# A change to a kernel

A Trainium2 kernel in Tile for eight cores. Each change is traced through the code before it is run; then its result is given, and at the end why.

## The inputs

From the reference program:

~~~python
D_MODEL = 1024
BATCH = 1
SEQ = 256
DEPTH = 1
N_ATTN_HEADS = 8
HEAD_DIM = 64
ATTN_WIDTH = N_ATTN_HEADS * HEAD_DIM
ROT_DIM = HEAD_DIM // 4
ROPE_THETA = 500000.0
MOBA_BLOCK = 256
MOBA_TOP_K = 3
Q_CHUNK = 64
SSM_WIDTH = D_MODEL // 2
SSM_GROUP = 16
N_SSM_GROUPS = SSM_WIDTH // SSM_GROUP
SSM_STATE = 64
DT_MIN = 1e-3
DT_MAX = 1e-1
D_FF = 2816
CONV_WIDTH = 3
IN_WIDTH = 3 * ATTN_WIDTH + SSM_WIDTH + 2 * D_MODEL
LN_EPS = 1e-5
DEEPNORM_ALPHA = (2.0 * DEPTH) ** 0.25
DEEPNORM_BETA = (8.0 * DEPTH) ** -0.25
NEG_INF = -1e30
kernel_name = 'moba_s5_gated_hybrid_deepnorm_block'
~~~

The reference program's inputs, by name, type and shape, before any split over the cores:

~~~text
x: bfloat16 [1, 256, 1024]
w_in: bfloat16 [1, 1024, 4096]
w_attn_proj: bfloat16 [1, 512, 1024]
ssm_a_re: bfloat16 [1, 32, 64]
ssm_a_im: bfloat16 [1, 32, 64]
ssm_log_dt: bfloat16 [1, 32]
ssm_b_re: bfloat16 [1, 32, 64, 16]
ssm_b_im: bfloat16 [1, 32, 64, 16]
ssm_c_re: bfloat16 [1, 32, 16, 64]
ssm_c_im: bfloat16 [1, 32, 16, 64]
ssm_d: bfloat16 [1, 32, 16]
w_glu: bfloat16 [1, 512, 512]
w_ssm_proj: bfloat16 [1, 512, 1024]
w_out: bfloat16 [1, 1024, 1024]
ln1_g: bfloat16 [1, 1024]
ln1_b: bfloat16 [1, 1024]
w_up: bfloat16 [1, 1024, 5632]
conv_w: bfloat16 [1, 3, 5632]
conv_b: bfloat16 [1, 5632]
w_down: bfloat16 [1, 2816, 1024]
ln2_g: bfloat16 [1, 1024]
ln2_b: bfloat16 [1, 1024]
~~~

## The kernel

This version passes the check below. Parts that the changes do not touch are left out, as marked.

~~~python
import math
import ml_dtypes
import numpy as np
from concourse import bass, mybir
AX = ("core_a", "core_b", "hbm")
BF = mybir.dt.bfloat16
F32 = mybir.dt.float32
I32 = mybir.dt.int32
ACT = mybir.ActivationFunctionType
ALU = mybir.AluOpType
XAX = mybir.AxisListType.X
GROUPS = [list(range(8))]
ALPHA = 2.0 ** 0.25
EPS = 1e-5
L = 4
NCH = 256 // L
NKV = L + 1 + NCH
PIECES = [(0, 8), (8, 8), (16, 6)]
TWO_PI = 2.0 * math.pi
PI_SAFE = 3.1415925
C_COS, C_SIN = 0, 64
NCF = 128
def input_shard_spec():
    return {
        "w_attn_proj": (None, None, AX),
# ... lines 26 to 36 left out
    }
def _const_tables():
    cf = np.zeros((128, NCF), np.float32)
    inv = 500000.0 ** (-np.arange(0, 16, 2, dtype=np.float32) / np.float32(16))
# ... lines 41 to 45 left out
    cb = np.zeros((128, 512), np.float32)
# ... lines 47 to 52 left out
def kernel(tc, ins, outs):
    nc = tc.nc
    V, S, G, T, SP = nc.vector, nc.scalar, nc.gpsimd, nc.tensor, nc.sync
    cf_np, cb_np = _const_tables()
    cf_d = nc.inline_tensor(cf_np, name="const_f32")
    cb_d = nc.inline_tensor(cb_np, name="const_bf16")
    ENG = mybir.EngineType
# ... lines 60 to 64 left out
    ):
        def sb(name, shape, dt=BF):
            return P.tile(shape, dt, name=name, tag=name)
        def ptr(name, shape):
            return PT.tile(shape, BF, name=name, tag="pt")
        def pmm(name, shape=(128, 512)):
            return PM.tile(list(shape), F32, name=name, tag="pm")
        def exchange(parts, behind=()):
            with tc.collective(replica_groups=GROUPS, shared_outs=[p[0] for p in parts], sems=len(parts)) as cc:
                incs = [
                    cc.remote_dma_broadcast_einops(o, i, remote_sem=s, repeat=pat, **({"sizes": {"p": 16}} if "j" in pat else {}))
                    for (o, i, pat), s in zip(parts, cc.sems)
                ]
                for tile_ in behind:
                    G.memset(tile_, 0.0)
                for (o, i, pat), s, inc in zip(parts, cc.sems, incs):
                    cc.wait_inc(s, inc, acquire=[o])
        def w_in_rows(ap, h):
            return ap.rearrange("(q j) n -> q j n", j=8)[:, 4 * h:4 * h + 4, :]
        ones = sb("ones", [128, 512])
# ... lines 85 to 94 left out
        V.tensor_tensor_scan(kv[:, L + 1:], stp[:, 0, :], stp[:, 1, :], -float(L), ALU.mult, ALU.add)
        warm = sb("warm", [1, 8], F32)
        xs = sb("xs", [128, 2, 1024])
        ldt = sb("ldt", [128, 2])
        are = sb("are", [128, 2])
        aim = sb("aim", [128, 2])
        bre = sb("bre", [128, 2, 2, 16])
        cri = sb("cri", [64, 2, 64])
        dsk = sb("dsk", [64, 1])
        ldv = ins["ssm_log_dt"][0].rearrange("(t g) -> g t", g=2)
        cb = sb("cb", [128, 512])
        SP.dma_start(out=xs[:, 0, :], in_=ins["x"][0][0:128, :])
        SP.dma_start(out=are[:], in_=ins["ssm_a_re"][0].flatten().rearrange("(t q) -> q t", q=128))
        SP.dma_start(out=xs[:, 1, :], in_=ins["x"][0][128:256, :])
        S.dma_start(out=ldt[0:64, :], in_=ldv[0].partition_broadcast(64))
        S.activation(warm[:, 0:1], ones[0:1, 0:1], ACT.Exp)
        G.dma_start(out=aim[:], in_=ins["ssm_a_im"][0].flatten().rearrange("(t q) -> q t", q=128))
        G.dma_start(out=ldt[64:128, :], in_=ldv[1].partition_broadcast(64))
        G.dma_start(out=cb[:, 0:128], in_=cb_d[:, 0:128])
        cf = sb("cf", [128, NCF], F32)
        G.dma_start(out=cf[:], in_=cf_d[:, :])
        for c, nm in enumerate(("ssm_b_re", "ssm_b_im")):
            S.dma_start(out=bre[:, c], in_=ins[nm][0].rearrange("(t g) p h -> (g p) t h", g=2))
        for c, nm in enumerate(("ssm_c_re", "ssm_c_im")):
            G.dma_start(out=cri[:, c], in_=ins[nm][0].rearrange("g h p -> (g h) p"))
        G.dma_start(out=dsk[:], in_=ins["ssm_d"][0].rearrange("g h -> (g h)").unsqueeze(1))
        G.dma_start(out=cb[:, 128:512], in_=cb_d[:, 128:512])
        wbd = sb("wbd", [128, 2, 2, L, 64])
        G.memset(wbd[:], 0.0)
        cpbd = sb("cpbd", [128, 2, 2, L + 1, 64])
        G.memset(cpbd[:], 0.0)
        gbw = sb("gbw", [128, 2, 352])
        gb_bc = sb("gb_bc", [128, 2, 1024])
        nms = sb("nms", [128, 2, 4, 32])
        ub = sb("ub", [128, 3, 2, 258])
        G.memset(ub[:, :, :, 0:2], 0.0)
        pid = SP.partition_id()
        w_in = ins["w_in"][0]
        wqkv = sb("wqkv", [128, 8, 3, 64])
        wu = sb("wu", [128, 8, 64])
        def load_win(dst, col, n):
            SP.dma_start(out=dst, in_=w_in[:, bass.ds(pid * n + col, n)].rearrange("(q j) n -> q j n", j=8))
        load_win(wqkv[:, :, 0, :], 0, 64)
        load_win(wqkv[:, :, 1, :], 512, 64)
        load_win(wu[:], 1536, 64)
        load_win(wqkv[:, :, 2, :], 1024, 64)
        wg = sb("wg", [128, 8, 2, 128])
        for i in range(2):
            load_win(wg[:, :, i, :], 2048 + 1024 * i, 128)
        wa = sb("wa", [128, 4, 128])
        SP.dma_start(out=wa[:], in_=ins["w_attn_proj"][0].rearrange("(q j) n -> q j n", j=4))
        wglu = sb("wglu", [128, 4, 512])
        SP.dma_start(out=wglu[:], in_=ins["w_glu"][0].rearrange("(q j) n -> q j n", j=4))
        ws = sb("ws", [128, 4, 128])
        SP.dma_start(out=ws[:], in_=ins["w_ssm_proj"][0].rearrange("(q j) n -> q j n", j=4))
        xo = sb("xo", [128, 2, 128])
        SP.dma_start(out=xo[:], in_=ins["x"][0][:, bass.ds(pid * 128, 128)].rearrange("(a p) n -> p a n", p=128))
        wout = sb("wout", [128, 8, 128])
        SP.dma_start(out=wout[:], in_=ins["w_out"][0].rearrange("(q j) n -> q j n", j=8))
        lnc = sb("lnc", [128, 1])
        gb2 = sb("gb2", [128, 2, 8])
        cwr = sb("cwr", [8, 352])
        rows = sb("rows", [128, 3, 128])
        SP.dma_start(out=lnc[:], in_=ins["ln1_g"][0][bass.ds(pid * 128, 128)].unsqueeze(1))
        for i, nm in enumerate(("ln1_g", "ln1_b")):
            SP.dma_start(out=gb2[:, i, :], in_=ins[nm][0].rearrange("(q j) -> q j", j=8))
        for i in range(2):
            SP.dma_start(out=cwr[3 * i:3 * i + 3, :], in_=ins["conv_w"][0][:, bass.ds(pid * 352 + 2816 * i, 352)])
            SP.dma_start(out=cwr[6 + i:7 + i, :], in_=ins["conv_b"][:, bass.ds(pid * 352 + 2816 * i, 352)])
        wup = sb("wup", [128, 8, 2, 352])
        wdn = [sb("wdn%d" % t, [128, J, 128]) for t, (j0, J) in enumerate(PIECES)]
        wdv = ins["w_down"][0].rearrange("(r f) n -> r f n", r=8)
        def load_up(i, h):
            SP.dma_start(
                out=wup[:, 4 * h:4 * h + 4, i, :],
                in_=w_in_rows(ins["w_up"][0][:, bass.ds(pid * 352 + 2816 * i, 352)], h),
            )
        ident = cb[:, 0:128]
        mask = cb[:, 128:256]
        cosv = cf[:, C_COS:C_COS + 64].rearrange("p (a i r) -> p a i r", a=2, i=2)
        sinv = cf[:, C_SIN:C_SIN + 64].rearrange("p (a i r) -> p a i r", a=2, i=2)
        pf = pmm("pf")
        def keep_clock(n):
            for _ in range(n):
                T.matmul(pf[:], lhsT=ones[:, 0:128], rhs=ones[:], start=True, stop=True)
        keep_clock(5)
        dt_t = sb("dt_t", [128, 2], F32)
        S.activation(dt_t[:], ldt[:], ACT.Exp)
        den = sb("den", [128, 4, 2], F32)
        th = sb("th", [128, 2], F32)
        ar = sb("ar", [128, 2], F32)
        V.tensor_mul(ar[:], are[:], dt_t[:])
        V.tensor_mul(th[:], aim[:], dt_t[:])
        magk = sb("magk", [128, 2, L + 1], F32)
        V.tensor_mul(magk[:], kv[:, 0:L + 1].unsqueeze(1).to_broadcast([128, 2, L + 1]), ar[:].unsqueeze(2).to_broadcast([128, 2, L + 1]))
        angt = sb("angt", [128, 2, NKV], F32)
        V.tensor_mul(angt[:], kv.unsqueeze(1).to_broadcast([128, 2, NKV]), th[:].unsqueeze(2).to_broadcast([128, 2, NKV]))
        mag = sb("mag", [128, 2, L + 1], F32)
        S.activation(mag[:], magk[:], ACT.Exp)
        S.activation(warm[:, 1:2], mag[0:1, 0, 0:1], ACT.Sin)
        qi = sb("qi", [128, 2, NKV], I32)
# ... lines 196 to 203 left out
        V.reciprocal(den[:, 3], den[:, 2])
        xT = sb("xT", [128, 2, 8, 128])
        xsv = xs[:].rearrange("p a (q j) -> p a j q", j=8)
        def x_transpose(a):
            ptx = ptr("pxt", [128, 8, 128])
            for j in range(8):
                T.transpose(ptx[:, j, :], xsv[:, a, j, :], ident)
            return ptx
        ptx0 = x_transpose(0)
        rr1 = sb("rr1", [128, 2, NKV], F32)
        V.scalar_tensor_tensor(rr1[:], sarg[:, 0], -1.0, sarg[:, 0], ALU.mult, ALU.max)
        V.tensor_scalar(sarg[:, 1], rr1[:], -1.0, math.pi / 2, ALU.mult, ALU.add)
        V.tensor_copy(xT[:, 0], ptx0[:])
        ptx1 = x_transpose(1)
        keep_clock(3)
        cri2 = sb("cri2", [64, 2, 2, 64])
        V.tensor_copy(cri2[:], cri[:].unsqueeze(2).to_broadcast([64, 2, 2, 64]))
        sc = sb("sc", [128, 2, 2, NKV], F32)
        S.activation(sc[:], sarg[:], ACT.Sin)
        S.copy(xT[:, 1], ptx1[:])
        pw = sb("pw", [128, 2, 2, L + 1], F32)
        V.tensor_mul(pw[:, 0], mag[:], sc[:, 1, :, 0:L + 1])
        V.tensor_mul(pw[:, 1], mag[:], sc[:, 0, :, 0:L + 1])
        S.activation(warm[:, 2:3], sc[0:1, 0, 0, 0:1], ACT.Exp)
        nn = sb("nn", [128, 2, 2], F32)
        V.tensor_scalar(nn[:, 0], pw[:, 0, :, 1], -1.0, None, ALU.add)
        V.tensor_copy(nn[:, 1], pw[:, 1, :, 1])
        zz = sb("zz", [128, 2, 2, 2], F32)
        V.tensor_mul(zz[:, 0], nn[:], are[:].unsqueeze(1).to_broadcast([128, 2, 2]))
        V.tensor_mul(zz[:, 1], nn[:], aim[:].unsqueeze(1).to_broadcast([128, 2, 2]))
        z0 = sb("z0", [128, 2, 2], F32)
        V.tensor_add(z0[:, 0], zz[:, 0, 0], zz[:, 1, 1])
# ... lines 236 to 246 left out
        sh = [128, 2, L, 16]
        def pb(c):
            return pz[:, c].unsqueeze(3).to_broadcast(sh)
        def bbc(c):
            return bre[:, c].unsqueeze(2).to_broadcast(sh)
        pq = pmm("pq", (128, 2, 2, 64))
        for a in range(2):
            for j in range(8):
                T.matmul(pq[:, a], lhsT=xT[:, a, j, :], rhs=wqkv[:, j, 0:2, :], start=j == 0, stop=j == 7)
        pct = ptr("pct", [128, 2, 64])
        for c in range(2):
            T.transpose(pct[:, c, :], cri2[:, c], cb[0:64, 0:64])
        cTc = sb("cTc", [128, 2, 2, 16])
        for t in range(2):
            for g2 in range(2):
                g = 2 * t + g2
                S.copy(cTc[64 * g2:64 * g2 + 64, :, t, :], pct[64 * g2:64 * g2 + 64, :, 16 * g:16 * g + 16])
        qk = sb("qk", [128, 2, 2, 64])
        rot = sb("rot", [128, 2, 2, 2, 16], F32)
        pu = pmm("pu", (64, 256))
        for j in range(8):
            T.matmul(pu[:], lhsT=wu[:, j, :], rhs=xT[:, :, j, :], start=j == 0, stop=j == 7)
        uT = sb("uT", [128, 256])
        G.tensor_mul(w4[:, 2], pb(0), bbc(1))
        V.tensor_mul(w4[:, 0], pb(0), bbc(0))
        V.tensor_mul(w4[:, 1], pb(1), bbc(1))
        V.tensor_mul(w4[:, 3], pb(1), bbc(0))
        V.tensor_sub(wk[:, :, 0], w4[:, 0], w4[:, 1])
        V.scalar_tensor_tensor(wk[:, :, 1], w4[:, 2], -1.0, w4[:, 3], ALU.mult, ALU.subtract)
        S.copy(qk[:, :, :, 16:64], pq[:, :, :, 16:64])
        V.tensor_mul(rot[:, 0], pq[:, :, :, 0:16], cosv)
        V.tensor_mul(rot[:, 1], pq[:, :, :, 0:16], sinv)
        for t in range(2):
            for g2 in range(2):
                g = 2 * t + g2
                o_, i_ = wbd[64 * g2:64 * g2 + 64, t, :, :, 16 * g:16 * g + 16], wk[64 * g2:64 * g2 + 64, t]
                if t == 0:
                    V.tensor_copy(o_, i_)
                else:
                    S.copy(o_, i_)
        V.tensor_sub(qk[:, :, :, 0:8], rot[:, 0, :, :, 0:8], rot[:, 1, :, :, 8:16])
        V.tensor_add(qk[:, :, :, 8:16], rot[:, 1, :, :, 0:8], rot[:, 0, :, :, 8:16])
        S.copy(uT[0:64, :], pu[:])
        S.copy(uT[64:128, 1:256], pu[:, 0:255])
        dgd = sb("dgd", [64, 64])
        G.tensor_mul(dgd[:], cb[0:64, 0:64], dsk[:, 0:1].to_broadcast([64, 64]))
        cp4 = sb("cp4", [128, 4, 2, L + 1, 16], F32)
        cpc = sb("cpc", [128, 2, 2, L + 1, 16])
        shc = [128, 2, L + 1, 16]
        for n, (c, d) in enumerate(((0, 0), (1, 1), (0, 1), (1, 0))):
            G.tensor_mul(cp4[:, n], cTc[:, c].unsqueeze(2).to_broadcast(shc), pw[:, d].unsqueeze(3).to_broadcast(shc))
        G.tensor_sub(cpc[:, 0], cp4[:, 0], cp4[:, 1])
        G.tensor_add(cpc[:, 1], cp4[:, 2], cp4[:, 3])
        for t in range(2):
            for g2 in range(2):
                g = 2 * t + g2
                G.tensor_copy(cpbd[64 * g2:64 * g2 + 64, :, t, :, 16 * g:16 * g + 16], cpc[64 * g2:64 * g2 + 64, :, t])
        d0 = sb("d0", [128, 2, 2, NCH], F32)
        for c in range(2):
            G.tensor_copy(d0[:, c], mag[:, :, L:L + 1].to_broadcast([128, 2, NCH]))
        G.memset(d0[:, :, :, 0:1], 0.0)
        for w in (gbw, nms):
            G.memset(w[:], 0.0)
        pqt = ptr("pqt", [64, 2, 256])
        for i in range(2):
            for a in range(2):
                T.transpose(pqt[:, i, a * 128:(a + 1) * 128], qk[:, a, i, :], ident)
        qkT = sb("qkT", [64, 2, 256])
        V.tensor_copy(qkT[:], pqt[:])
        pwt = [ptr("pwt", [128, 2, 2, 128]), PM.tile([128, 2, 2, 128], BF, name="pwt1", tag="pm")]
        wT = sb("wT", [128, 2, 2, 2, 128])
        for t in range(2):
            for c in range(2):
                for m in range(L // 2):
                    T.transpose(pwt[t][:, c, m, :], wbd[:, t, c, 2 * m:2 * m + 2, :], ident)
        V.tensor_copy(wT[:, 0], pwt[0][:])
        S.copy(wT[:, 1], pwt[1][:])
        pS = [pmm("pS", (128, 256)) for a in range(2)]
        T.matmul(pS[0][:, 0:128], lhsT=ident, rhs=mask, start=True, stop=False)
        T.matmul(pS[0][:, 0:128], lhsT=qkT[:, 0, 0:128], rhs=qkT[:, 1, 0:128], start=False, stop=True)
        T.matmul(pS[1][:], lhsT=qkT[:, 0, 128:256], rhs=qkT[:, 1, :], start=True, stop=False)
        T.matmul(pS[1][:, 128:256], lhsT=ident, rhs=mask, start=False, stop=True)
        mx = sb("mx", [128, 2], F32)
        nmx = sb("nmx", [128, 2], F32)
        V.reduce_max(mx[:, 0:1], pS[0][:, 0:128], XAX)
        V.reduce_max(mx[:, 1:2], pS[1][:], XAX)
        V.tensor_scalar(nmx[:], mx[:], -0.125, None, ALU.mult)
        pr = sb("pr", [128, 2, 256])
        sm = sb("sm", [128, 2], F32)
        S.activation(pr[:, 0, 0:128], pS[0][:, 0:128], ACT.Exp, bias=nmx[:, 0:1], scale=0.125, accum_out=sm[:, 0:1])
        S.activation(pr[:, 1, :], pS[1][:], ACT.Exp, bias=nmx[:, 1:2], scale=0.125, accum_out=sm[:, 1:2])
        pe = pmm("pe", (128, 2, 2, NCH))
        uTv = uT[:].rearrange("p (j s) -> p s j", s=L)
        for c in range(2):
            for t in range(2):
                for m in range(L // 2):
                    T.matmul(pe[:, c, t, :], lhsT=wT[:, t, c, m, :], rhs=uTv[:, L - 1 - 2 * m, :], start=m == 0, stop=m == L // 2 - 1)
        cos4 = sc[:, 1, :, L + 1:].unsqueeze(1).to_broadcast([128, 2, 2, NCH])
        sin4 = sc[:, 0, :, L + 1:].unsqueeze(1).to_broadcast([128, 2, 2, NCH])
        mm1 = sb("mm1", [128, 2, 2, NCH], F32)
        mm2 = sb("mm2", [128, 2, 2, NCH], F32)
        V.tensor_mul(mm1[:], pe[:], cos4)
        V.tensor_mul(mm2[:], pe[:], sin4)
        ff = sb("ff", [128, 2, 2, NCH], F32)
        V.tensor_sub(ff[:, 0], mm1[:, 0], mm2[:, 1])
        V.tensor_add(ff[:, 1], mm1[:, 1], mm2[:, 0])
        gg = sb("gg", [128, 2, 2, NCH], F32)
        V.tensor_tensor_scan(
            gg[:].rearrange("p a b c -> p (a b c)"), d0[:].rearrange("p a b c -> p (a b c)"),
            ff[:].rearrange("p a b c -> p (a b c)"), 0.0, ALU.mult, ALU.add,
        )
        rs = sb("rs", [128, 2], F32)
        V.reciprocal(rs[:], sm[:])
        pn = sb("pn", [128, 2, 256])
        V.tensor_scalar(pn[:, 0, 0:128], pr[:, 0, 0:128], rs[:, 0:1], None, ALU.mult)
        V.tensor_scalar(pn[:, 1, :], pr[:, 1, :], rs[:, 1:2], None, ALU.mult)
        pv = pmm("pv", (128, 2, 64))
        for a in range(2):
            for j in range(8):
                T.matmul(pv[:, a], lhsT=xT[:, a, j, :], rhs=wqkv[:, j, 2, :], start=j == 0, stop=j == 7)
        vt = sb("vt", [128, 2, 64])
        S.copy(vt[:], pv[:])
        S.activation(warm[:, 3:4], sm[0:1, 1:2], ACT.Gelu_apprx_tanh)
        pg = [pmm("pg", (128, 256)) for i in range(2)]
        def gate_proj(i, j0=0, j1=8):
            for j in range(j0, j1):
                T.matmul(pg[i][:], lhsT=wg[:, j, i, :], rhs=xT[:, :, j, :], start=j == 0, stop=j == 7)
        gate_proj(0)
        gate_proj(1, 0, 2)
        ppt = ptr("ppt", [128, 3, 128])
        T.transpose(ppt[:, 0, :], pn[:, 0, 0:128], ident)
        T.transpose(ppt[:, 1, :], pn[:, 1, 0:128], ident)
        T.transpose(ppt[:, 2, :], pn[:, 1, 128:256], ident)
        pnT = sb("pnT", [128, 3, 128])
        S.copy(pnT[:], ppt[:])
        pk = pmm("pk", (64, L, 64))
        for k in range(L):
            n = 0
            for t in range(2):
                for c in range(2):
                    T.matmul(pk[:, k, :], lhsT=wbd[:, t, c, k, :], rhs=cpbd[:, c, t, 0, :], start=n == 0, stop=n == 3)
                    n += 1
        kT = sb("kT", [64, L, 64])
        S.copy(kT[:], pk[:])
        mm3 = sb("mm3", [128, 2, 2, NCH], F32)
        mm4 = sb("mm4", [128, 2, 2, NCH], F32)
        V.tensor_mul(mm3[:], gg[:], cos4)
        V.tensor_mul(mm4[:], gg[:], sin4)
        hh = sb("hh", [128, 2, 2, NCH])
        V.tensor_add(hh[:, 0], mm3[:, 0], mm4[:, 1])
        V.tensor_sub(hh[:, 1], mm3[:, 1], mm4[:, 0])
        pa = pmm("pa", (64, 256))
        T.matmul(pa[:, 0:128], lhsT=vt[:, 0, :], rhs=pnT[:, 0, :], start=True, stop=True)
        T.matmul(pa[:, 128:256], lhsT=vt[:, 0, :], rhs=pnT[:, 1, :], start=True, stop=False)
        T.matmul(pa[:, 128:256], lhsT=vt[:, 1, :], rhs=pnT[:, 2, :], start=False, stop=True)
        aT = sb("aT", [64, 256])
        S.copy(aT[:], pa[:])
        py = pmm("py", (64, NCH, L))
        uTj = uT[0:64, :].rearrange("p (j s) -> p j s", s=L)
        T.matmul(py[:], lhsT=dgd[:], rhs=uTj, start=True, stop=False)
        for k in range(L):
            T.matmul(py[:, :, k:L], lhsT=kT[:, k, :], rhs=uTj[:, :, 0:L - k], start=False, stop=False)
        n = 0
        for s in range(L):
            for c in range(2):
                for t in range(2):
                    n += 1
                    T.matmul(py[:, 1:NCH, s], lhsT=cpbd[:, c, t, s + 1, :], rhs=hh[:, c, t, 0:NCH - 1], start=False, stop=n == 4 * L)
        yT = sb("yT", [64, 2, 128])
        for a in range(2):
            S.activation(yT[:, a, :], py[:].rearrange("p j s -> p (j s)")[:, a * 128:(a + 1) * 128], ACT.Gelu_apprx_tanh)
        ag = sb("ag", [128, 4, 256])
        yg = sb("yg", [128, 2, 4, 128])
        P4 = "R (p j) f -> S (R p) j f"
        exchange([(ag[:], aT[:], P4), (yg[:, 0], yT[:, 0, :], P4), (yg[:, 1], yT[:, 1, :], P4)], behind=[wup[0:1, 0:1, 0, 0:1]])
        load_up(0, 0)
        load_up(0, 1)
        load_up(1, 0)
        load_up(1, 1)
        gate_proj(1, 2, 8)
        tg = sb("tg", [128, 2, 256], F32)
        ga = sb("ga", [128, 2, 256], F32)
        for i, c in ((0, 0.5), (1, 0.25)):
            S.activation(tg[:, i], pg[i][:], ACT.Tanh, scale=0.5)
            V.tensor_scalar(ga[:, i], tg[:, i], c, c, ALU.mult, ALU.add)
        lncf = sb("lncf", [128, 1], F32)
        V.tensor_copy(lncf[:], lnc[:])
        identf = sb("identf", [128, 128], F32)
        V.tensor_copy(identf[:], ident)
        pA = pmm("pA", (128, 256))
        for j in range(4):
            T.matmul(pA[:], lhsT=wa[:, j, :], rhs=ag[:, j, :], start=j == 0, stop=j == 3)
# ... lines 439 to 443 left out
        pzs = [pmm("pz", (128, 2, 128)) for ii in range(4)]
        def glu_half(ii, a):
            for j in range(4):
                T.matmul(pzs[ii][:, a, :], lhsT=wgluv[:, j, ii, :], rhs=yg[:, a, j, :], start=j == 0, stop=j == 3)
        def glu(ii, a=slice(0, 2)):
            S.activation(tz[:, ii, a], pzs[ii][:, a], ACT.Tanh, scale=0.5)
            V.tensor_mul(s2[:, ii, a], tz[:, ii, a], yg[:, a, ii, :])
        pSs = [pmm("pSs", (128, 128)) for a in range(2)]
        def s_proj(m, j, a, start, stop):
            T.matmul(pSs[a][:], lhsT=ws[:, j, :], rhs=m, start=start, stop=stop)
        for ii, a in ((0, 0), (1, 0), (0, 1), (1, 1), (2, 0), (2, 1), (3, 0), (3, 1)):
# ... lines 455 to 477 left out
        for t, (j0, J) in enumerate(PIECES):
            M = 16 * J
            T.transpose(pcw[0:M, t, :], cwr[:, 16 * j0:16 * (j0 + J)], cb[0:8, 0:8])
        V.tensor_copy(cw[:, 0:2, :], pcw[:, 0:2, :])
        V.tensor_copy(cw[0:96, 2, :], pcw[0:96, 2, :])
        px = [pmm("px", (128, 128)) for a in range(2)]
        for a in range(2):
            for i in range(2):
                T.matmul(px[a][:], lhsT=xo[:, a, :], rhs=cb[:, 256 + 128 * i:384 + 128 * i], start=i == 0, stop=False)
        pgb = pmm("pgb", (128, 352))
        def gb_up(j0, j1):
            for j in range(j0, j1):
                for i in range(2):
                    r = 64 * i + 32 * (j % 2)
                    T.matmul(pgb[r:r + 2, :], lhsT=gb2[:, :, j], rhs=wup[:, j, i, :], start=j < 2, stop=j >= 6, tile_position=(0, r))
        dgc = sb("dgc", [128, 3, 3, 128])
        for t, (j0, J) in enumerate(PIECES):
            M = 16 * J
            for k in range(3):
                V.tensor_scalar(dgc[0:M, t, k, 0:M], cb[0:M, 0:M], cw[0:M, t, 3 + k:4 + k], None, ALU.mult)
        gb_up(0, 8)
        for r in range(0, 128, 32):
            S.copy(gbw[r:r + 2, r // 64, :], pgb[r:r + 2, :])
        rg = sb("rg", [128, 2, 128])
        rb = sb("rb", [128, 2, 128])
        sq = sb("sq", [128, 2, 128])
        rf = sb("rf", [128, 2, 128], F32)
        for a in range(2):
            for j in range(8):
                T.matmul(px[a][:], lhsT=wout[:, j, :], rhs=mg[:, a, j, :], start=False, stop=j == 7)
            V.tensor_scalar(rg[:, a, :], px[a][:], lncf[:, 0:1], None, ALU.mult)
            V.tensor_copy(rb[:, a, :], px[a][:])
            S.activation(sq[:, a, :], rb[:, a, :], ACT.Square)
        for a in range(2):
            S.copy(rf[:, a, :], px[a][:])
        p1 = pmm("p1", (128, 4))
        for i, m in enumerate((rb, sq)):
            for a in range(2):
# ... lines 516 to 525 left out
        for i, nm in enumerate(("ln1_g", "ln1_b", "ln2_g")):
            SP.dma_start(out=rows[:, i, :], in_=ins[nm][0][bass.ds(pid * 128, 128)].partition_broadcast(128))
        for t, (j0, J) in enumerate(PIECES):
            SP.dma_start(out=wdn[t][:], in_=wdv[:, 16 * j0:16 * (j0 + J), :].rearrange("r (p j) n -> r p (j n)", j=J))
        for i, nm in enumerate(("ln2_g", "ln2_b")):
            SP.dma_start(out=gb_bc[:, i, :], in_=ins[nm][0].partition_broadcast(128))
        def token_stats(tag, sg_t):
            red = sb("red" + tag, [128, 2, 2], F32)
            cst = sb("cst" + tag, [128, 6, 2], F32)
            V.reduce_sum(red[:], sg_t[:].rearrange("p r (s a) -> p s a r", s=2), XAX)
            V.scalar_tensor_tensor(cst[:, 1], red[:, 0], -1.0 / 1024, red[:, 0], ALU.mult, ALU.mult)
            V.tensor_add(cst[:, 2], cst[:, 1], red[:, 1])
            V.tensor_scalar(cst[:, 2], cst[:, 2], 0.0, None, ALU.max)
            S.activation(cst[:, 4], cst[:, 2], ACT.Sqrt, bias=epst[:, 0:1], scale=1.0 / 1024)
            V.tensor_scalar(cst[:, 5], red[:, 0], -1.0 / 1024, None, ALU.mult)
            return red, cst
        order = [(t, i) for t in range(3) for i in (0, 1)]
        pups = {}
        def up_main(n, a, js=range(8)):
            t, i = order[n]
            j0, J = PIECES[t]
            M = 16 * J
            if n not in pups:
                pups[n] = pmm("pup", (128, 2, 128))
            p = pups[n]
            if a is None:
                for j in js:
                    T.matmul(p[0:M], lhsT=wup[:, j, i, 16 * j0:16 * (j0 + J)], rhs=rr[:, :, j, :], start=j == 0, stop=False)
                return
            for j in range(8):
                T.matmul(p[0:M, a, :], lhsT=wup[:, j, i, 16 * j0:16 * (j0 + J)], rhs=rr[:, a, j, :], start=False, stop=False)
        def up_close(n):
            t, i = order[n]
            j0, J = PIECES[t]
            M = 16 * J
            T.matmul(pups[n][0:M], lhsT=gbw[:, i, 16 * j0:16 * (j0 + J)], rhs=rw[:], start=False, stop=True)
            V.tensor_mul(ub[0:M, t, i, 2:258], pups[n][0:M], rstd[0:M, :])
        gls = {}
        def conv_gate(t):
            M = 16 * PIECES[t][1]
            pc = pmm("pc", (128, 256))
            for k in range(3):
                T.matmul(pc[0:M, :], lhsT=dgc[0:M, t, k, 0:M], rhs=ub[0:M, t, 1, k:k + 256], start=k == 0, stop=k == 2)
            gls[t] = sb("gl%d" % t, [128, 256])
            S.activation(gls[t][0:M, :], pc[0:M, :], ACT.Gelu_apprx_tanh, bias=cw[0:M, t, 7:8])
        ats = {}
        cvs = {}
        def conv_tap(t):
            M = 16 * PIECES[t][1]
            cv = cvs[t] = sb("cv%d" % t, [128, 2, 256])
            S.activation(cv[0:M, 0], ub[0:M, t, 0, 2:258], ACT.Identity, bias=cw[0:M, t, 6:7], scale=cw[0:M, t, 2:3])
        def conv_val(t):
            M = 16 * PIECES[t][1]
            cv = cvs[t]
            ats[t] = sb("at%d" % t, [128, 256])
            V.scalar_tensor_tensor(cv[0:M, 1], ub[0:M, t, 0, 1:257], cw[0:M, t, 1:2], cv[0:M, 0], ALU.mult, ALU.add)
            V.scalar_tensor_tensor(cv[0:M, 0], ub[0:M, t, 0, 0:256], cw[0:M, t, 0:1], cv[0:M, 1], ALU.mult, ALU.add)
        def conv_out(t, ta=slice(0, 256)):
            M = 16 * PIECES[t][1]
            V.tensor_mul(ats[t][0:M, ta], cvs[t][0:M, 0, ta], gls[t][0:M, ta])
        red, cst = token_stats("a", sg)
        rep4 = [128, 2, 4, 1]
        V.tensor_copy(nms[:, :, :, 0:1], cst[:, 5].unsqueeze(2).unsqueeze(3).to_broadcast(rep4))
        V.tensor_scalar(cst[:, 0], red[:, 0], 1.0 / 1024, None, ALU.mult)
        V.reciprocal(cst[:, 3], cst[:, 4])
        V.tensor_copy(nms[:, :, :, 1:2], cst[:, 4].unsqueeze(2).unsqueeze(3).to_broadcast(rep4))
        S.activation(warm[:, 5:6], cst[0:1, 4, 0:1], ACT.Gelu_apprx_tanh)
        for n in range(2):
            pups[n] = pmm("pup", (128, 2, 128))
            T.matmul(pups[n][:], lhsT=zrow[:, 0:128], rhs=zrow[:], start=True, stop=False)
        up_main(0, 0)
        up_main(1, 0)
        up_main(0, 1)
        prw = ptr("prw", [128, 256])
        for a in range(2):
            T.transpose(prw[:, a * 128:(a + 1) * 128], nms[:, a], ident)
        rw = sb("rw", [128, 256])
        V.tensor_copy(rw[:], prw[:])
        pbc = PT.tile([128, 256], F32, name="pbc", tag="pt")
        for a in range(2):
            T.transpose(pbc[:, a * 128:(a + 1) * 128], cst[:, 3, a:a + 1].to_broadcast([128, 128]), identf[:])
        rstd = sb("rstd", [128, 256], F32)
        S.copy(rstd[:], pbc[:])
        up_main(1, 1)
        up_main(2, None, range(0, 5))
        up_close(0)
        conv_tap(0)
        up_close(1)
        up_main(2, None, range(5, 8))
        up_close(2)
        conv_val(0)
        up_main(3, None, range(0, 2))
        conv_gate(0)
        conv_tap(1)
        up_main(3, None, range(2, 8))
        conv_out(0)
        up_close(3)
        conv_val(1)
        up_main(4, None, range(0, 4))
        conv_gate(1)
        up_main(4, None, range(4, 8))
        up_close(4)
        conv_tap(2)
# ... lines 629 to 639 left out
        with tc.collective(replica_groups=GROUPS, shared_outs=[a_[:] for a_, _ in sends], sems=4) as cc:
            incs = []
            def take(n):
                cc.wait_inc(cc.sems[n], incs[n], acquire=[sends[n][0][:]])
            for n, (dst, src) in enumerate(sends):
# ... lines 645 to 647 left out
            for n in range(1, 4):
                take(n)
        def act(t, j, a):
            return ac2[a][:, j, :] if t == 2 else acts[t][:, j, a * 128:(a + 1) * 128]
        prt = pmm("prt", (128, 2, 128))
# ... lines 653 to 660 left out
        for t, (j0, J) in enumerate(PIECES):
# ... lines 662 to 676 left out
        PT2 = "R p f -> S p R f"
        exchange([(sg2[:], st2[:], PT2)] + [(rr2[:, a], r2g[:, a, :], PT2) for a in range(2)])
        keep_clock(4)
        po = [[pmm("po") for n in range(2)] for a in range(2)]
        dgs = sb("dgs", [128, 3, 2, 128])
        def po_add(a, n, lhsT, rhs, start, stop):
            T.matmul(po[a][n][:], lhsT=lhsT, rhs=rhs, start=start, stop=stop)
        def diag(i, a, col):
            V.tensor_scalar(dgs[:, i, a, :], ident, col, None, ALU.mult)
        for a in range(2):
            po_add(a, 1, ident, gb_bc[:, 1, 512:1024], True, False)
        red2, cst2 = token_stats("b", sg2)
        for a in range(2):
            diag(0, a, cst2[:, 5, a:a + 1])
        V.reciprocal(cst2[:, 3], cst2[:, 4])
        V.tensor_mul(cst2[:, 0], cst2[:, 5], cst2[:, 3])
        for a in range(2):
            diag(1, a, cst2[:, 4, a:a + 1])
            diag(2, a, cst2[:, 0, a:a + 1])
        ob = sb("ob", [128, 2, 1024])
        po_add(0, 0, ident, rr2[:, 0, 0:4, :], True, False)
        po_add(0, 0, dgs[:, 0, 0, :], gb_bc[:, 0, 0:512], False, False)
        for a in range(2):
            po_add(a, 0, dgs[:, 1, a, :], gb_bc[:, 1, 0:512], False, True)
            S.activation(ob[:, a, 0:512], po[a][0][:], ACT.Copy, scale=cst2[:, 3, a:a + 1])
            po_add(a, 1, dgs[:, 2, a, :], gb_bc[:, 0, 512:1024], False, True)
            V.scalar_tensor_tensor(
                ob[:, a, 512:1024].rearrange("p (r f) -> p r f", r=4), rr2[:, a, 4:8, :], cst2[:, 3, a:a + 1],
                po[a][1][:].rearrange("p (r f) -> p r f", r=4), ALU.mult, ALU.add,
            )
            if a == 0:
                po_add(1, 0, ident, rr2[:, 1, 0:4, :], True, False)
                po_add(1, 0, dgs[:, 0, 1, :], gb_bc[:, 0, 0:512], False, False)
            for n in range(2):
# ... lines 711 to 713 left out
~~~

## The check

Each version is built for the chip and then run in the instruction-level simulator with its race detector on. The run must end, and the outputs must be finite and agree with the reference within bounds. A version can fail by a data race, a semaphore race, a deadlock, NaN or inf, wrong values, a read of memory that it has not written, or a refusal by the build. The simulator fills memory that was never written with NaN and refuses most reads of bytes that still belong to an earlier tile. Tile gives a tile its slot at its first write; tiles of one tag take their slots in the order in which the code first writes them, while other ready work may be reordered; a deadlock over slots is found when the kernel is built. The race detector takes semaphore waits and drains, with what follows from them, as order. Queue order serves between TensorE's matmuls and transposes, except in the row-tile case below; on another engine it does not order a compute instruction's write after an earlier compute instruction's read, whatever the distance. It also counts as data races, when nothing orders them, two engines on one PSUM bank and 32-partition quadrant, reads included; two matmuls from different row tiles of one tiling mode into one bank and quadrant; and two Pool instructions in which different Q7 cores both read or both write the same 16 partitions, the cores being counted from each operand's start partition. A wait on an engine's compute instruction covers its earlier compute instructions. Most reads of SBUF or PSUM bytes last written under another tensor's name are refused, padding included.

## Change 1, to the kernel above

~~~diff
--- before.py
+++ after.py
@@ -107,10 +107,10 @@
         SP.dma_start(out=are[:], in_=ins["ssm_a_re"][0].flatten().rearrange("(t q) -> q t", q=128))
         SP.dma_start(out=xs[:, 1, :], in_=ins["x"][0][128:256, :])
         S.dma_start(out=ldt[0:64, :], in_=ldv[0].partition_broadcast(64))
+        S.dma_start(out=cb[:, 0:128], in_=cb_d[:, 0:128])
         S.activation(warm[:, 0:1], ones[0:1, 0:1], ACT.Exp)
         G.dma_start(out=aim[:], in_=ins["ssm_a_im"][0].flatten().rearrange("(t q) -> q t", q=128))
         G.dma_start(out=ldt[64:128, :], in_=ldv[1].partition_broadcast(64))
-        G.dma_start(out=cb[:, 0:128], in_=cb_d[:, 0:128])
         cf = sb("cf", [128, NCF], F32)
         G.dma_start(out=cf[:], in_=cf_d[:, :])
         for c, nm in enumerate(("ssm_b_re", "ssm_b_im")):
@@ -121,6 +121,10 @@
         G.dma_start(out=cb[:, 128:512], in_=cb_d[:, 128:512])
         wbd = sb("wbd", [128, 2, 2, L, 64])
         G.memset(wbd[:], 0.0)
+        cri2 = sb("cri2", [64, 2, 2, 64])
+        G.tensor_copy(cri2[:], cri[:].unsqueeze(2).to_broadcast([64, 2, 2, 64]))
+        gb2 = sb("gb2", [128, 8, 32])
+        G.memset(gb2[:], 0.0)
         cpbd = sb("cpbd", [128, 2, 2, L + 1, 64])
         G.memset(cpbd[:], 0.0)
         gbw = sb("gbw", [128, 2, 352])
@@ -151,24 +155,25 @@
         SP.dma_start(out=xo[:], in_=ins["x"][0][:, bass.ds(pid * 128, 128)].rearrange("(a p) n -> p a n", p=128))
         wout = sb("wout", [128, 8, 128])
         SP.dma_start(out=wout[:], in_=ins["w_out"][0].rearrange("(q j) n -> q j n", j=8))
-        lnc = sb("lnc", [128, 1])
-        gb2 = sb("gb2", [128, 2, 8])
-        cwr = sb("cwr", [8, 352])
-        rows = sb("rows", [128, 3, 128])
-        SP.dma_start(out=lnc[:], in_=ins["ln1_g"][0][bass.ds(pid * 128, 128)].unsqueeze(1))
-        for i, nm in enumerate(("ln1_g", "ln1_b")):
-            SP.dma_start(out=gb2[:, i, :], in_=ins[nm][0].rearrange("(q j) -> q j", j=8))
-        for i in range(2):
-            SP.dma_start(out=cwr[3 * i:3 * i + 3, :], in_=ins["conv_w"][0][:, bass.ds(pid * 352 + 2816 * i, 352)])
-            SP.dma_start(out=cwr[6 + i:7 + i, :], in_=ins["conv_b"][:, bass.ds(pid * 352 + 2816 * i, 352)])
         wup = sb("wup", [128, 8, 2, 352])
-        wdn = [sb("wdn%d" % t, [128, J, 128]) for t, (j0, J) in enumerate(PIECES)]
-        wdv = ins["w_down"][0].rearrange("(r f) n -> r f n", r=8)
         def load_up(i, h):
             SP.dma_start(
                 out=wup[:, 4 * h:4 * h + 4, i, :],
                 in_=w_in_rows(ins["w_up"][0][:, bass.ds(pid * 352 + 2816 * i, 352)], h),
             )
+        load_up(0, 0)
+        load_up(0, 1)
+        lnc = sb("lnc", [128, 1])
+        cwr = sb("cwr", [8, 352])
+        rows = sb("rows", [128, 3, 128])
+        SP.dma_start(out=lnc[:], in_=ins["ln1_g"][0][bass.ds(pid * 128, 128)].unsqueeze(1))
+        for i, nm in enumerate(("ln1_g", "ln1_b")):
+            SP.dma_start(out=gb2[:, :, i], in_=ins[nm][0].rearrange("(q j) -> q j", j=8))
+        for i in range(2):
+            SP.dma_start(out=cwr[3 * i:3 * i + 3, :], in_=ins["conv_w"][0][:, bass.ds(pid * 352 + 2816 * i, 352)])
+            SP.dma_start(out=cwr[6 + i:7 + i, :], in_=ins["conv_b"][:, bass.ds(pid * 352 + 2816 * i, 352)])
+        wdn = [sb("wdn%d" % t, [128, J, 128]) for t, (j0, J) in enumerate(PIECES)]
+        wdv = ins["w_down"][0].rearrange("(r f) n -> r f n", r=8)
         ident = cb[:, 0:128]
         mask = cb[:, 128:256]
         cosv = cf[:, C_COS:C_COS + 64].rearrange("p (a i r) -> p a i r", a=2, i=2)
@@ -177,7 +182,7 @@
         def keep_clock(n):
             for _ in range(n):
                 T.matmul(pf[:], lhsT=ones[:, 0:128], rhs=ones[:], start=True, stop=True)
-        keep_clock(5)
+        keep_clock(9)
         dt_t = sb("dt_t", [128, 2], F32)
         S.activation(dt_t[:], ldt[:], ACT.Exp)
         den = sb("den", [128, 4, 2], F32)
@@ -215,9 +220,7 @@
         V.tensor_scalar(sarg[:, 1], rr1[:], -1.0, math.pi / 2, ALU.mult, ALU.add)
         V.tensor_copy(xT[:, 0], ptx0[:])
         ptx1 = x_transpose(1)
-        keep_clock(3)
-        cri2 = sb("cri2", [64, 2, 2, 64])
-        V.tensor_copy(cri2[:], cri[:].unsqueeze(2).to_broadcast([64, 2, 2, 64]))
+        keep_clock(1)
         sc = sb("sc", [128, 2, 2, NKV], F32)
         S.activation(sc[:], sarg[:], ACT.Sin)
         S.copy(xT[:, 1], ptx1[:])
@@ -256,11 +259,6 @@
         pct = ptr("pct", [128, 2, 64])
         for c in range(2):
             T.transpose(pct[:, c, :], cri2[:, c], cb[0:64, 0:64])
-        cTc = sb("cTc", [128, 2, 2, 16])
-        for t in range(2):
-            for g2 in range(2):
-                g = 2 * t + g2
-                S.copy(cTc[64 * g2:64 * g2 + 64, :, t, :], pct[64 * g2:64 * g2 + 64, :, 16 * g:16 * g + 16])
         qk = sb("qk", [128, 2, 2, 64])
         rot = sb("rot", [128, 2, 2, 2, 16], F32)
         pu = pmm("pu", (64, 256))
@@ -273,9 +271,6 @@
         V.tensor_mul(w4[:, 3], pb(1), bbc(0))
         V.tensor_sub(wk[:, :, 0], w4[:, 0], w4[:, 1])
         V.scalar_tensor_tensor(wk[:, :, 1], w4[:, 2], -1.0, w4[:, 3], ALU.mult, ALU.subtract)
-        S.copy(qk[:, :, :, 16:64], pq[:, :, :, 16:64])
-        V.tensor_mul(rot[:, 0], pq[:, :, :, 0:16], cosv)
-        V.tensor_mul(rot[:, 1], pq[:, :, :, 0:16], sinv)
         for t in range(2):
             for g2 in range(2):
                 g = 2 * t + g2
@@ -284,8 +279,16 @@
                     V.tensor_copy(o_, i_)
                 else:
                     S.copy(o_, i_)
+        V.tensor_mul(rot[:, 0], pq[:, :, :, 0:16], cosv)
+        V.tensor_mul(rot[:, 1], pq[:, :, :, 0:16], sinv)
+        S.copy(qk[:, :, :, 16:64], pq[:, :, :, 16:64])
         V.tensor_sub(qk[:, :, :, 0:8], rot[:, 0, :, :, 0:8], rot[:, 1, :, :, 8:16])
         V.tensor_add(qk[:, :, :, 8:16], rot[:, 1, :, :, 0:8], rot[:, 0, :, :, 8:16])
+        cTc = sb("cTc", [128, 2, 2, 16])
+        for t in range(2):
+            for g2 in range(2):
+                g = 2 * t + g2
+                S.copy(cTc[64 * g2:64 * g2 + 64, :, t, :], pct[64 * g2:64 * g2 + 64, :, 16 * g:16 * g + 16])
         S.copy(uT[0:64, :], pu[:])
         S.copy(uT[64:128, 1:256], pu[:, 0:255])
         dgd = sb("dgd", [64, 64])
@@ -312,7 +315,7 @@
             for a in range(2):
                 T.transpose(pqt[:, i, a * 128:(a + 1) * 128], qk[:, a, i, :], ident)
         qkT = sb("qkT", [64, 2, 256])
-        V.tensor_copy(qkT[:], pqt[:])
+        S.copy(qkT[:], pqt[:])
         pwt = [ptr("pwt", [128, 2, 2, 128]), PM.tile([128, 2, 2, 128], BF, name="pwt1", tag="pm")]
         wT = sb("wT", [128, 2, 2, 2, 128])
         for t in range(2):
@@ -328,13 +331,6 @@
         T.matmul(pS[1][:, 128:256], lhsT=ident, rhs=mask, start=False, stop=True)
         mx = sb("mx", [128, 2], F32)
         nmx = sb("nmx", [128, 2], F32)
-        V.reduce_max(mx[:, 0:1], pS[0][:, 0:128], XAX)
-        V.reduce_max(mx[:, 1:2], pS[1][:], XAX)
-        V.tensor_scalar(nmx[:], mx[:], -0.125, None, ALU.mult)
-        pr = sb("pr", [128, 2, 256])
-        sm = sb("sm", [128, 2], F32)
-        S.activation(pr[:, 0, 0:128], pS[0][:, 0:128], ACT.Exp, bias=nmx[:, 0:1], scale=0.125, accum_out=sm[:, 0:1])
-        S.activation(pr[:, 1, :], pS[1][:], ACT.Exp, bias=nmx[:, 1:2], scale=0.125, accum_out=sm[:, 1:2])
         pe = pmm("pe", (128, 2, 2, NCH))
         uTv = uT[:].rearrange("p (j s) -> p s j", s=L)
         for c in range(2):
@@ -347,38 +343,27 @@
         mm2 = sb("mm2", [128, 2, 2, NCH], F32)
         V.tensor_mul(mm1[:], pe[:], cos4)
         V.tensor_mul(mm2[:], pe[:], sin4)
+        V.reduce_max(mx[:, 0:1], pS[0][:, 0:128], XAX)
         ff = sb("ff", [128, 2, 2, NCH], F32)
         V.tensor_sub(ff[:, 0], mm1[:, 0], mm2[:, 1])
         V.tensor_add(ff[:, 1], mm1[:, 1], mm2[:, 0])
+        V.reduce_max(mx[:, 1:2], pS[1][:], XAX)
+        V.tensor_scalar(nmx[:], mx[:], -0.125, None, ALU.mult)
+        pr = sb("pr", [128, 2, 256])
+        sm = sb("sm", [128, 2], F32)
+        S.activation(pr[:, 0, 0:128], pS[0][:, 0:128], ACT.Exp, bias=nmx[:, 0:1], scale=0.125, accum_out=sm[:, 0:1])
+        S.activation(pr[:, 1, :], pS[1][:], ACT.Exp, bias=nmx[:, 1:2], scale=0.125, accum_out=sm[:, 1:2])
         gg = sb("gg", [128, 2, 2, NCH], F32)
         V.tensor_tensor_scan(
             gg[:].rearrange("p a b c -> p (a b c)"), d0[:].rearrange("p a b c -> p (a b c)"),
             ff[:].rearrange("p a b c -> p (a b c)"), 0.0, ALU.mult, ALU.add,
         )
-        rs = sb("rs", [128, 2], F32)
-        V.reciprocal(rs[:], sm[:])
-        pn = sb("pn", [128, 2, 256])
-        V.tensor_scalar(pn[:, 0, 0:128], pr[:, 0, 0:128], rs[:, 0:1], None, ALU.mult)
-        V.tensor_scalar(pn[:, 1, :], pr[:, 1, :], rs[:, 1:2], None, ALU.mult)
         pv = pmm("pv", (128, 2, 64))
         for a in range(2):
             for j in range(8):
                 T.matmul(pv[:, a], lhsT=xT[:, a, j, :], rhs=wqkv[:, j, 2, :], start=j == 0, stop=j == 7)
         vt = sb("vt", [128, 2, 64])
         S.copy(vt[:], pv[:])
-        S.activation(warm[:, 3:4], sm[0:1, 1:2], ACT.Gelu_apprx_tanh)
-        pg = [pmm("pg", (128, 256)) for i in range(2)]
-        def gate_proj(i, j0=0, j1=8):
-            for j in range(j0, j1):
-                T.matmul(pg[i][:], lhsT=wg[:, j, i, :], rhs=xT[:, :, j, :], start=j == 0, stop=j == 7)
-        gate_proj(0)
-        gate_proj(1, 0, 2)
-        ppt = ptr("ppt", [128, 3, 128])
-        T.transpose(ppt[:, 0, :], pn[:, 0, 0:128], ident)
-        T.transpose(ppt[:, 1, :], pn[:, 1, 0:128], ident)
-        T.transpose(ppt[:, 2, :], pn[:, 1, 128:256], ident)
-        pnT = sb("pnT", [128, 3, 128])
-        S.copy(pnT[:], ppt[:])
         pk = pmm("pk", (64, L, 64))
         for k in range(L):
             n = 0
@@ -388,6 +373,29 @@
                     n += 1
         kT = sb("kT", [64, L, 64])
         S.copy(kT[:], pk[:])
+        S.activation(warm[:, 3:4], sm[0:1, 1:2], ACT.Gelu_apprx_tanh)
+        rs = sb("rs", [128, 2], F32)
+        V.reciprocal(rs[:], sm[:])
+        pn = sb("pn", [128, 2, 256])
+        S.activation(pn[:, 0, 0:128], pr[:, 0, 0:128], ACT.Copy, scale=rs[:, 0:1])
+        S.activation(pn[:, 1, :], pr[:, 1, :], ACT.Copy, scale=rs[:, 1:2])
+        pg = [pmm("pg", (128, 256)) for i in range(2)]
+        def gate_proj(i, j0=0, j1=8):
+            for j in range(j0, j1):
+                T.matmul(pg[i][:], lhsT=wg[:, j, i, :], rhs=xT[:, :, j, :], start=j == 0, stop=j == 7)
+        gate_proj(0)
+        gate_proj(1, 0, 2)
+        py = pmm("py", (64, NCH, L))
+        uTj = uT[0:64, :].rearrange("p (j s) -> p j s", s=L)
+        T.matmul(py[:], lhsT=dgd[:], rhs=uTj, start=True, stop=False)
+        for k in range(L):
+            T.matmul(py[:, :, k:L], lhsT=kT[:, k, :], rhs=uTj[:, :, 0:L - k], start=False, stop=False)
+        ppt = ptr("ppt", [128, 3, 128])
+        T.transpose(ppt[:, 0, :], pn[:, 0, 0:128], ident)
+        T.transpose(ppt[:, 1, :], pn[:, 1, 0:128], ident)
+        T.transpose(ppt[:, 2, :], pn[:, 1, 128:256], ident)
+        pnT = sb("pnT", [128, 3, 128])
+        S.copy(pnT[:], ppt[:])
         mm3 = sb("mm3", [128, 2, 2, NCH], F32)
         mm4 = sb("mm4", [128, 2, 2, NCH], F32)
         V.tensor_mul(mm3[:], gg[:], cos4)
@@ -401,11 +409,6 @@
         T.matmul(pa[:, 128:256], lhsT=vt[:, 1, :], rhs=pnT[:, 2, :], start=False, stop=True)
         aT = sb("aT", [64, 256])
         S.copy(aT[:], pa[:])
-        py = pmm("py", (64, NCH, L))
-        uTj = uT[0:64, :].rearrange("p (j s) -> p j s", s=L)
-        T.matmul(py[:], lhsT=dgd[:], rhs=uTj, start=True, stop=False)
-        for k in range(L):
-            T.matmul(py[:, :, k:L], lhsT=kT[:, k, :], rhs=uTj[:, :, 0:L - k], start=False, stop=False)
         n = 0
         for s in range(L):
             for c in range(2):
@@ -418,9 +421,7 @@
         ag = sb("ag", [128, 4, 256])
         yg = sb("yg", [128, 2, 4, 128])
         P4 = "R (p j) f -> S (R p) j f"
-        exchange([(ag[:], aT[:], P4), (yg[:, 0], yT[:, 0, :], P4), (yg[:, 1], yT[:, 1, :], P4)], behind=[wup[0:1, 0:1, 0, 0:1]])
-        load_up(0, 0)
-        load_up(0, 1)
+        exchange([(ag[:], aT[:], P4), (yg[:, 0], yT[:, 0, :], P4), (yg[:, 1], yT[:, 1, :], P4)], behind=[wup[0:1, 0:1, 1, 0:1]])
         load_up(1, 0)
         load_up(1, 1)
         gate_proj(1, 2, 8)
@@ -489,15 +490,13 @@
             for j in range(j0, j1):
                 for i in range(2):
                     r = 64 * i + 32 * (j % 2)
-                    T.matmul(pgb[r:r + 2, :], lhsT=gb2[:, :, j], rhs=wup[:, j, i, :], start=j < 2, stop=j >= 6, tile_position=(0, r))
+                    T.matmul(pgb[r:r + 32, :], lhsT=gb2[:, j, :], rhs=wup[:, j, i, :], start=j < 2, stop=j >= 6, tile_position=(0, r))
         dgc = sb("dgc", [128, 3, 3, 128])
         for t, (j0, J) in enumerate(PIECES):
             M = 16 * J
             for k in range(3):
                 V.tensor_scalar(dgc[0:M, t, k, 0:M], cb[0:M, 0:M], cw[0:M, t, 3 + k:4 + k], None, ALU.mult)
         gb_up(0, 8)
-        for r in range(0, 128, 32):
-            S.copy(gbw[r:r + 2, r // 64, :], pgb[r:r + 2, :])
         rg = sb("rg", [128, 2, 128])
         rb = sb("rb", [128, 2, 128])
         sq = sb("sq", [128, 2, 128])
@@ -589,6 +588,8 @@
         V.tensor_scalar(cst[:, 0], red[:, 0], 1.0 / 1024, None, ALU.mult)
         V.reciprocal(cst[:, 3], cst[:, 4])
         V.tensor_copy(nms[:, :, :, 1:2], cst[:, 4].unsqueeze(2).unsqueeze(3).to_broadcast(rep4))
+        for i in range(2):
+            S.copy(gbw[64 * i:64 * i + 64, i, :], pgb[64 * i:64 * i + 64, :])
         S.activation(warm[:, 5:6], cst[0:1, 4, 0:1], ACT.Gelu_apprx_tanh)
         for n in range(2):
             pups[n] = pmm("pup", (128, 2, 128))
@@ -596,6 +597,7 @@
         up_main(0, 0)
         up_main(1, 0)
         up_main(0, 1)
+        up_main(1, 1)
         prw = ptr("prw", [128, 256])
         for a in range(2):
             T.transpose(prw[:, a * 128:(a + 1) * 128], nms[:, a], ident)
@@ -605,13 +607,12 @@
         for a in range(2):
             T.transpose(pbc[:, a * 128:(a + 1) * 128], cst[:, 3, a:a + 1].to_broadcast([128, 128]), identf[:])
         rstd = sb("rstd", [128, 256], F32)
-        S.copy(rstd[:], pbc[:])
-        up_main(1, 1)
-        up_main(2, None, range(0, 5))
+        V.tensor_copy(rstd[:], pbc[:])
+        up_main(2, None, range(0, 2))
         up_close(0)
         conv_tap(0)
         up_close(1)
-        up_main(2, None, range(5, 8))
+        up_main(2, None, range(2, 8))
         up_close(2)
         conv_val(0)
         up_main(3, None, range(0, 2))
@@ -688,11 +689,12 @@
         red2, cst2 = token_stats("b", sg2)
         for a in range(2):
             diag(0, a, cst2[:, 5, a:a + 1])
+        diag(1, 0, cst2[:, 4, 0:1])
         V.reciprocal(cst2[:, 3], cst2[:, 4])
         V.tensor_mul(cst2[:, 0], cst2[:, 5], cst2[:, 3])
-        for a in range(2):
-            diag(1, a, cst2[:, 4, a:a + 1])
-            diag(2, a, cst2[:, 0, a:a + 1])
+        diag(2, 0, cst2[:, 0, 0:1])
+        diag(1, 1, cst2[:, 4, 1:2])
+        diag(2, 1, cst2[:, 0, 1:2])
         ob = sb("ob", [128, 2, 1024])
         po_add(0, 0, ident, rr2[:, 0, 0:4, :], True, False)
         po_add(0, 0, dgs[:, 0, 0, :], gb_bc[:, 0, 0:512], False, False)
~~~

### Trace

1. Hunks in order.
- `cb[:, 0:128]` load: Pool queue to ScalarE queue.
- `cri2` copy: VectorE to Pool, earlier. `gb2` becomes [128, 8, 32], memset on Pool.
- `load_up(0, *)` early; `lnc`, `cwr`, `rows`, `wdn` after it; `gb2` loads go to `gb2[:, :, i]`.
- `keep_clock` 5 to 9 and 3 to 1 (bank of `pf`).
- `cTc` copies (read `pct`, tag pt) and `qk`/`rot` (read `pq`, tag pm) reordered.
- `qkT` copy to ScalarE.
- `reduce_max`, exps, `rs`, `pn` moved; `pn` becomes two ScalarE Copies.
- tag pm order: `pk` before `pg`, `py` before `pa`.
- `behind` touches `wup[0:1, 0:1, 1, 0:1]`.
- `gb_up` writes 32 rows per quadrant; `gbw` copies become two of 64 rows, later.
- `up_main(1, 1)` earlier, `up_main(2)` split 0-2/2-8, `rstd` to VectorE.
- `diag` order at the end.

2. ScalarE load of the identity. Does it cast? A DMA from ScalarE is HWDGE, and the Trainium skill's DMA page allows a dtype cast only from GpSimd. `cb` is bf16; `cb_d` comes from `cb_np`, whose float32 start is printed and whose return is among the left-out lines of `_const_tables`. The name `const_bf16` and the otherwise unused `ml_dtypes` import fit a bf16 table, but the line is unseen. The printed lines show no cast. `cb = sb("cb", [128, 512])` precedes the load, and columns 128:512, still from Pool, are disjoint.

3. `cri2` on Pool: SBUF to SBUF, bf16, starting at partition 0, so legal there. Its source `cri[:, c]` is written for c = 0, 1 by the two DMAs above it, and Tile puts a semaphore between. Core split: `wbd` memset, `cri2`, `gb2` memset and `cpbd` memset all start at partition 0, so core k keeps partitions 16k on each neighbour. The only reader is the `pct` transpose, later. The old definition is removed, so the name is made once.

4. `gb2`: is each element written before it is read? The memset covers [128, 8, 32]; DMAs i = 0, 1 then fill columns 0 and 1 of each j, step 32 elements. The memset-to-DMA overlap is tracked, and the two DMAs name different bytes. Partition is dim 0 in both patterns. Each DMA has 1024 two-byte runs, 64 per engine when spread over 16, far below 65,535. The source order `(q j) -> q j` matches [128, 8]. Growth is 512 - 32 = 480 bytes per partition.

5. `gb_up`, by hand. j = 0: i = 0 writes rows 0-31, i = 1 rows 64-95, start true. j = 1: rows 32-63 and 96-127, start true. j = 2: rows 0-31 again, accumulating; j = 6 and 7 stop. Does a later start clear an earlier partial sum? The PSUM page of the Trainium skill gives the zero region as the bank times the quadrants written, and each start falls in its own quadrant. All tiles sit at row 0 with K = 128, so only column tiles differ and no row-tile clash arises. `lhsT=gb2[:, j, :]` has 32 columns, out 32 × 352 fp32 = 1408 bytes, one bank. Rows 2-31 of each quadrant are exact zeros from the memset.

6. `gbw`: i = 0 copies rows 0-63 to plane 0, i = 1 rows 64-127 to plane 1. All 128 rows of `pgb` were written in step 5. The other halves hold the Pool memset zero from the `(gbw, nms)` loop. `rw` is the transpose of `nms`, whose rows 32q and 32q+1 hold -mean and std, the others zero. The product is the same sum as with two rows per quadrant. First reader: `up_close(0)`, after the copies.

7. Does the longer life of `pgb` starve tag pm? At `p1` at most `pf`, `px` twice, `pgb`, `p1` are live together, five; `px` ends at `rf`. In the code the copies come before `pups[0]` is first written. The stage between has lines 516-525 left out. The copies depend on `gb_up` and on the Pool memset of `gbw`, and ScalarE reaches them after the `Sqrt`, which waits on the exchange rather than on any pup tile. No cycle.

8. Slots in the attention part. First writes now run pS0, pS1, pe, pv, pk, pg0, pg1, py, pa. With `pf`, at pk the live set is at most pf, pS0, pS1, pe, pv, pk. pe is released by `mm2`, pS by the exps, pv by `vt`, pk by `kT`. Could TensorE wait for a slot whose release needs later TensorE work? The exps need `nmx`, which needs VectorE past `ff`, which needs only the `pe` matmuls, already issued. `vt` and `kT` follow on ScalarE, needing only pv and pk. At pa the live set is pf, pg0, pg1, py, pa: five, the same as the old order's pf, pg0, pg1, pa, py.

9. `py` before `ppt`: needs `dgd`, `kT`, `uT`, all written above. `start=True` on the whole `py[:]`, then k = 0 over 0:4, k = 3 over column 3, and later the s loop closes at n = 16. `pa` and `ppt` are other tiles in other banks, so the open group stands. `kT` depends on `pk`, which reads `cpbd[..., 0, :]` written by Pool earlier.

10. `pn` on ScalarE: `ACT.Copy` with `scale=rs[:, 0:1]`, SBUF input, bf16 SBUF output; `ob` also uses `ACT.Copy` with a scale from `cst2`. `rs` comes from VectorE after `sm`, filled by `accum_out` in both columns. Columns 128:256 of plane 0 stay unwritten, and the transposes read only 0:128 of it. The Gelu warm-up may change the table first; the ScalarE page lists copy as in every set.

11. Reordered PSUM readers: `pct` is read by `cTc` before `pqt` is written; `cTc` feeds `cp4` later. `qkT` on ScalarE reads bf16 PSUM, which ScalarE may do. `pq` is read by VectorE and ScalarE; Tile serialises same-bank pairs of two engines. `uT[64:128, 0]` is unwritten in print, yet `uTv` uses s = 3 and s = 1, so column 0 is not reached.

12. `wup`: `load_up` is defined after `pid` and `wup`, before use. `load_up(0, 0)` and `(0, 1)` fill i = 0; the `behind` memset hits j = 0, i = 1, then `load_up(1, 0)` overwrites it under a tracked dependency. `gb_up` and `up_main` read after all four.

13. Tail: `up_main(1, 1)` moves ahead of `prw`, with pup 1 opened by `zrow`. `up_main(2)` j = 0, 1 then 2..7: start only at j = 0, all eight covered once. `rstd` on VectorE reads fp32 `pbc` before `up_close`. `diag(2, 0)` and `diag(2, 1)` follow the write of `cst2[:, 0]`; `diag(1, *)` needs only `cst2[:, 4]`. All six are written before their `po_add`.

14. Weighing: no printed line yields a fault. The riskiest new access is the 64-row read of `pgb`, closed by `pgb[r:r + 32, :]` with `G.memset(gb2[:], 0.0)`; what remains is the unseen dtype of `cb_np` behind the ScalarE load. The forecast is that the version should pass.

Verdict before the run: it passes the check (chance of passing: 88 in 100).

### Result

The version passed the check.

## Why change 1 passed

A near version read memory that it had not written, or went out of bounds:

~~~text
concourse.bass_interp.WorkerFailure: Worker process crashed during simulation: 1 (exit code 1), 2 (exit code 1), 3 (exit code 1), 4 (exit code 1), 5 (exit code 1), 6 (exit code 1), 7 (exit code 1), 8 (exit code 1)
Worker 1 raised RuntimeError: Attempt to read data for sbuf tensor rot_298 (id: 67) accessed memory that's uninitialized
(The other workers' errors are in this exception's `raised`, and on stderr.)
~~~

From that version to this one:

~~~diff
--- before.py
+++ after.py
@@ -280,9 +280,9 @@
                 else:
                     S.copy(o_, i_)
-        V.tensor_sub(qk[:, :, :, 0:8], rot[:, 0, :, :, 0:8], rot[:, 1, :, :, 8:16])
-        V.tensor_add(qk[:, :, :, 8:16], rot[:, 1, :, :, 0:8], rot[:, 0, :, :, 8:16])
         V.tensor_mul(rot[:, 0], pq[:, :, :, 0:16], cosv)
         V.tensor_mul(rot[:, 1], pq[:, :, :, 0:16], sinv)
         S.copy(qk[:, :, :, 16:64], pq[:, :, :, 16:64])
+        V.tensor_sub(qk[:, :, :, 0:8], rot[:, 0, :, :, 0:8], rot[:, 1, :, :, 8:16])
+        V.tensor_add(qk[:, :, :, 8:16], rot[:, 1, :, :, 0:8], rot[:, 0, :, :, 8:16])
         cTc = sb("cTc", [128, 2, 2, 16])
         for t in range(2):
~~~

The place most easily broken is the moved rotary block. `rot` gets its bytes only from `V.tensor_mul(rot[:, 0], pq[:, :, :, 0:16], cosv)` and the matching `rot[:, 1]` line with `sinv`. Change 1 moves both below the `wbd` copies. They still stand above `V.tensor_sub(qk[:, :, :, 0:8], ...)` and the following `V.tensor_add`, which read elements 0:8 and 8:16 of both planes. The two multiplies fill all 16 elements of each plane, so every read has an earlier writer under that name.

The near version has the sub and add above the multiplies. Its message names the tile: "sbuf tensor rot_298" with memory "that's uninitialized". The message does not name the instruction; the reader is likely `tensor_sub`, the first to read `rot` there. The deciding rule comes from the code's order and the message: a read that needs a tile's values needs a writer earlier in program order, and a later write cannot supply it.

The other large risk, `gbw` now taking whole 64-row halves of `pgb`, is kept right by `T.matmul(pgb[r:r + 32, :], lhsT=gb2[:, j, :], ...)`, which writes every row, and by `G.memset(gb2[:], 0.0)`.

On a chip. No chip run of this version is shown, and a pass in the simulator leaves that open.

The trace in hindsight. The forecast was right, but the trace did not close the place the near version broke. Step 11 lists "Reordered PSUM readers" and checks who reads `pq`, yet no step checks that the `rot` multiplies stay above the `tensor_sub` and `tensor_add`. Steps 5 and 6 decided the other main risk soundly: 32 rows per quadrant, four quadrants, all 128 rows of `pgb` written.

Recounted: 480 bytes of growth, 64 runs per engine, 1408 bytes per `pgb` row, and n = 16 all hold. 

Step 2 rested on the unseen return of `_const_tables`; the pass settles that the ScalarE load is accepted. Step 7 leaned on left-out lines, and the pass settles that no slot cycle arises.

To carry over. When a change moves a block that writes a scratch tile and then reads it, check that each write of that tile still precedes, in program order, every read that needs its values.
